# A change to a kernel

A Trainium2 kernel in raw Bass. Each change is traced through the code before it is run; then its result is given, and at the end why.

## The inputs

From the reference program:

~~~python
D_MODEL = 1024
BATCH = 1
SEQ = 512
DEPTH = 1
CHUNK = 64
Q_BLOCK = 128
EPS = 1e-6
NEG_INF = -1e30
N_ATTN_HEADS = 8
HEAD_DIM = D_MODEL // (2 * N_ATTN_HEADS)
V_HEAD_DIM = 2 * HEAD_DIM
QK_WIDTH = N_ATTN_HEADS * 2 * HEAD_DIM
ATTN_WIDTH = N_ATTN_HEADS * V_HEAD_DIM
D_RNN = (5 * D_MODEL) // 4
RNN_BLOCK = 64
N_RNN_BLOCKS = D_RNN // RNN_BLOCK
CONV_WIDTH = 4
RG_C = 8.0
N_BRANCH = 2
IN_SPLITS = (QK_WIDTH, 2 * QK_WIDTH, 2 * QK_WIDTH + ATTN_WIDTH,
             2 * QK_WIDTH + ATTN_WIDTH + D_RNN, 2 * QK_WIDTH + ATTN_WIDTH + 2 * D_RNN)
IN_COLS = 2 * QK_WIDTH + ATTN_WIDTH + 2 * D_RNN + N_BRANCH * D_MODEL
PEER_HEADS = 8
PEER_N_KEYS = 128
PEER_N_EXPERTS = PEER_N_KEYS ** 2
PEER_QDIM = 256
PEER_HALF = PEER_QDIM // 2
PEER_TOPK = 16
PEER_BLOCK = 128
MEM_LEN = 256
HEAD_DIM_2 = 64
ATTN_WIDTH_2 = D_MODEL // 2
N_Q_HEADS = ATTN_WIDTH_2 // HEAD_DIM_2
N_KV_HEADS = N_Q_HEADS // 4
Q_PER_KV = N_Q_HEADS // N_KV_HEADS
WINDOW = 128
BLOCK = 128
def setup_inputs(seed=0):
    out = dict(first_inputs(seed))
    for name, value in second_inputs(seed + 1).items():
        if name != "x":
            out[name + "_2"] = value
    return out
def setup_inputs(seed=0):
    import zlib
    import numpy as np
    out = dict(_drawn_inputs(seed))
    spreads = {}
    factors = {'b_gate': 4.836,
     'q_norm_g': 3.118,
     'k_norm_g': 2.879,
     'lambda_k2': 5.692,
     'subln_g': 2.781,
     'b_rg_a': 8.0,
     'b_rg_x': 8.0,
     'g_ffn1_2': 2.948,
     'g_mix_2': 3.229,
     'g_q_2': 8.0,
     'g_k_2': 8.0,
     'sinks_2': 200.0,
     'b_dw_2': 17.972,
     'g_conv_ln_2': 17.658,
     'b_conv_ln_2': 44.163,
     'g_mem_2': 8.0,
     'g_mq_2': 8.0,
     'g_mk_2': 8.0,
     'g_ffn2_2': 3.291}
    for name, (base, spread) in spreads.items():
        noise = np.random.default_rng([zlib.crc32(name.encode()), seed]).standard_normal(out[name].shape)
        drawn = base * np.exp(spread * noise) if base else spread * noise
        out[name] = jnp.asarray(drawn.astype(out[name].dtype))
    for name, factor in factors.items():
        out[name] = (out[name] * factor).astype(out[name].dtype)
    return out
~~~

## The kernel

This version passes the check below. Parts that the changes do not touch are left out, as marked.

~~~python
from contextlib import ExitStack
import concourse.bass as bass
from concourse import mybir
F32 = mybir.dt.float32
F32R = mybir.dt.float32r
BF16 = mybir.dt.bfloat16
U32 = mybir.dt.uint32
I32 = mybir.dt.int32
ALU = mybir.AluOpType
ACT = mybir.ActivationFunctionType
AX_X = mybir.AxisListType.X
T = 512
D = 1024
# ... lines 14 to 29 left out
NP = _cols()
# ... lines 31 to 34 left out
def unit_order():
# ... lines 36 to 49 left out
        u += [("w_in", h, 1024), ("w_in", 8 + h, 1024), ("w_in", 16 + h, 1024)]
        u += [("w_in", 44 + h, 1024)] * (h >= EARLY)
# ... lines 52 to 63 stand in the diff
    for f in ("1", "2"):
        if f == "2":
            u += [("w_mkv", c, 1024) for c in range(4)]
            u += [("w_in2", c, 1024) for c in (4, 5, 6, 8, 7, 9, 0, 1, 2, 3, 10, 11)]
            u += [("w_out2", m, 1024) for m in range(8)]
# ... lines 69 to 76 left out
    def __init__(self, sem, step=1):
        self.sem, self.step, self.n, self.at = sem, step, 0, {}
    def up(self, *names):
        self.n += self.step
        for name in names:
            self.at[name] = self.n
        return self.sem
class Blank:
    def then_inc(self, sem, n):
        return self
# ... lines 87 to 92 left out
class Waits:
    def __init__(self, eng, units):
        self.eng, self.seen, self.units, self.j = eng, {}, units, 0
    def wait_ge(self, signal, name):
        counting = not self.eng
        v = name if isinstance(name, int) else signal.at.get(name, 0) if counting else signal.at[name]
        if v > self.seen.get(id(signal), 0) and not counting:
            self.seen[id(signal)] = v
            self.eng.wait_ge(signal.sem, v)
    def unit(self, name, i):
        j = self.j
        assert self.units[j][:2] == (name, i), (self.units[j], name, i)
        self.j += 1
        return j
def f(ap):
    return ap.bitcast(F32)
def attention_order():
    out, ready, past, o_wait = [], {}, {"scores": -1, "values": -1}, []
# ... lines 111 to 161 left out
    for _ in side:
# ... lines 163 to 165 left out
def peer_order():
    out, s = [], 0
    def u(n):
        nonlocal s
        for _ in range(min(n, 1024 - s)):
            out.append(("u", s))
# ... lines 172 to 178 stand in the diff
        for step in (("cand", h), ("best", h), ("pick", h, 0), ("pick", h, 1)):
            out.append(step)
            u(8)
    out.append(("soft",))
    u(20)
    for z in range(3):
        out.append(("over", z))
        u(6)
    left = 8 * (128 - s // 8 - 9)
    for q in range(3):
        out.append(("rows", q))
    for q in range(128):
        if q + 3 < 128:
            out.append(("rows", q + 3))
        for k in range(4 * q, 4 * q + 4):
            out.append(("g", k))
            if k % 4 == 3 and q:
                out.append(("put", q - 1))
            u((k + 1) * left // 512 - k * left // 512)
    out.append(("put", 127))
    u(8 * (124 - s // 8))
    out.append(("ga",))
    u(1024)
    return out
def mixer_order():
    out, queries, mem, held, bank, before, at = [], set(), set(), set(), {}, {0: "ug", 1: "u"}, 0
# ... lines 205 to 212 left out
        bank[x] = (b, before[b])
        before[b] = x
# ... lines 215 to 275 left out
    for _ in q_proj(0):
# ... lines 277 to 296 left out
        for _ in g:
            pass
    return out, bank
def build(nc, a, out):
    with ExitStack() as ctx:
        signals = []
        def signal(name, step=1):
# ... lines 304 to 313 left out
        NRAW, NW = 5, 5
        raw_t, _ = at("raw", NRAW * 1024, F32)
        whl_t, _ = at("whl", NW * 2048, F32R)
        X_t, _ = at("X", 4096, F32)
        H_t, h_off = at("H", 8192, F32R)
        GA_t, _ = at("GA", 8192, F32, offset=h_off)
        S_t, s_off = at("S", 16384, F32R)
        ST_t, _ = at("ST", 16384, F32, offset=s_off)
        scr_t, _ = at("scr", 10 * 512, F32)
        pad_t, _ = at("pad", 2 * 544, F32)
        cst_t, _ = at("cst", NC_, F32)
        prm_t, _ = at("prm", NP, F32)
        cos_t, _ = at("rope", 1024, F32)
        idb_t, _ = at("idb", 128, BF16, size=2)
        m2b_t, _ = at("m2b", 256, BF16, size=2)
        m1b_t, _ = at("m1b", 64, BF16, size=2)
        sm_t, _ = at("sm", 256, F32)
        su_t, _ = at("su", 256, U32)
        assert pos[0] <= nc.sbuf_usable_end
        pb = [ctx.enter_context(nc.psum_tensor(f"pb{i}", [128, 512], F32)) for i in range(8)]
        bank = [pb[i][:, :] for i in range(8)]
# ... lines 335 to 339 left out
        def prm(name, i=0, n=1):
            return prm_t[:, PCOLS[name] + i:PCOLS[name] + i + n]
        ident, ones, blk, iota = cst(C_ID, 128), cst(C_ONE, 128), cst(C_BLK, 128), cst(C_IOTA, 128)
# ... lines 343 to 345 left out
        X = cut(X_t, 8)
        Hh, Hl = cut(H_t, 8), cut(H_t[:, 4096:8192], 8)
        scr = cut(scr_t, 10)
# ... lines 349 to 354 stand in the diff
            return ST_t[:, o:o + n]
        def raw(j):
            return raw_t[:, j % NRAW * 1024:j % NRAW * 1024 + units[j][2]]
        def whi(j, o=0, n=None):
            return whl_t[:, j % NW * 2048 + o:j % NW * 2048 + o + (n or units[j][2])]
        def wlo(j, o=0, n=None):
            return whi(j, 1024 + o, n or units[j][2])
        prod, act, dve, pool = signal("pe_products"), signal("act_results"), signal("dve_results"), signal("pool_results")
# ... lines 363 to 366 left out
        pos_in, mem_in = signal("positions_landed", 16), [signal(f"memory_landed{i}", 16) for i in range(4)]
# ... lines 368 to 372 left out
        x_out = signal("result_stored", 16)
# ... lines 374 to 379 stand in the diff
        oh, ol, ohf, olf = cut(S_t, 8), cut(S_t[:, 4096:8192], 8), cut(ST_t, 8), cut(ST_t[:, 4096:8192], 8)
# ... lines 381 to 383 left out
        vvf = [cut(ST_t[:, 12288 + 1024 * i:13312 + 1024 * i], 2) for i in range(2)]
# ... lines 385 to 390 stand in the diff
        vals = sm_t[:, 0:128].rearrange("p (c b k) -> p c b k", c=2, b=4)
# ... lines 392 to 397 left out
        hot2 = [pad[0][:, 0:512], pad[1][:, 0:512], cos_t[:, 0:512], cos_t[:, 512:1024]]
# ... lines 399 to 406 left out
        def hid(i):
# ... lines 408 to 411 left out
        nh, nl = cut(S_t[:, 6144:8192], 8, 256), cut(S_t[:, 14336:16384], 8, 256)
# ... lines 413 to 419 left out
        mem_x = [scr[k // 2][:, 256 * (k % 2):256 * (k % 2) + 256] for k in range(8)]
        mem_s = [scr[4 + k // 2][:, 256 * (k % 2):256 * (k % 2) + 256] for k in range(8)]
# ... lines 422 to 444 left out
        def tensor(eng, e):
            q = Waits(eng, units)
            def triple(o, lh, ll, h, l, start, stop):
                e.matmul(o, lh, h, start=start, stop=False, skip_group_check=True)
                e.matmul(o, lh, l, start=False, stop=False, skip_group_check=True)
                return e.matmul(o, ll, h, start=False, stop=stop, skip_group_check=True)
            def linear(j, o, hh, hl, ready, done, ks=range(8), kk=8, n=T, start=True, stop=True):
                q.wait_ge(w_lo, j + 1)
                for k in ks:
                    q.wait_ge(dve, ready[k])
                    c = slice(128 * k, 128 * k + 128)
                    last = triple(o[:, 0:n], whi(j)[:, c], wlo(j)[:, c], hh[k], hl[k],
# ... lines 457 to 464 stand in the diff
                        q.wait_ge(w_lo, j + i + 1)
# ... lines 466 to 471 stand in the diff
                    last = e.matmul(b, lhs, s, start=k == 0, stop=k == len(sq) - 1, skip_group_check=True)
                last.then_inc(prod.up(("sums", tag)), 1)
            h1 = [("h", "1", k) for k in range(8)]
            def gates_of_rnn(m):
                j = q.unit("w_in", 52 + m)
                q.wait_ge(act, ("r_sig", m - 2) if m > 1 else 0)
                linear(j, bank[4 + 2 * (m % 2)], Hh, Hl, h1, ("rgate", m))
# ... lines 479 to 532 left out
            def first_attention():
                for step in attention:
# ... lines 535 to 584 left out
                    elif what == "scores":
# ... lines 586 to 595 left out
                        for c in range(2):
                            b, r, t = bank[2 + 2 * (n % 2) + c], slice(64 * c, 64 * c + 64), slice(128 * qb, 128 * qb + 128)
                            triple(b[:, 0:keys], q_h[r, t], q_l[r, t], k_h[r, 0:keys], k_l[r, 0:keys], True, False)
                            last = e.matmul(b[:, keys - 64:keys], idb_t[:, :], m1b_t[:, :], start=False, stop=True,
                                            skip_group_check=True)
# ... lines 601 to 631 left out
            def merge():
# ... lines 633 to 638 left out
                for m in range(8):
# ... lines 640 to 645 left out
                    linear(q.unit("w_out", m), bank[m % 2], mh, ml, [("merged", k) for k in range(8)], ("out", m))
# ... lines 647 to 677 stand in the diff
                    elif what == "sk":
                        h, c = step[1:]
                        n = 2 * h + c
                        j = q.unit("sk", n)
                        q.wait_ge(w_lo, j + 1)
                        q.wait_ge(dve, ("pq", n))
# ... lines 684 to 687 left out
                        last.then_inc(prod.up(("w", j), ("sk", n)), 1)
                    elif what == "over":
                        z = step[1]
                        if z == 0:
                            q.wait_ge(act, ("rstd", "2"))
# ... lines 693 to 713 left out
                for g in range(16):
                    w = wac[g % 2]
                    for half in range(2):
                        for p in range(4):
# ... lines 718 to 720 left out
                            for i in range(2):
                                for d in range(4):
                                    m = 4 * half + d
                                    if p == 0 and i == 0:
                                        if g:
                                            q.wait_ge(dve, ("pv", g - 1, m))
# ... lines 727 to 733 left out
                                    if p == 3 and i == 1:
                                        last.then_inc(prod.up(("pv", g, m), *([("w", j)] if d == 3 else [])), 1)
# ... lines 736 to 757 stand in the diff
                        z = [hid(i0 + i) for i in range(n)]
                        for m in range(8):
                            j = q.unit("wd" + f_, (gi - 1) * 8 + m)
                            u = 8 * (gi - 1) + m - 3
                            if u >= 0:
                                q.wait_ge(dve, ("ffn", tag, 1 + u // 8, u % 8))
# ... lines 764 to 778 stand in the diff
                two(j, (bank[0], bank[1]), Hh, Hl, hx, ("k2", "v2"))
                q.wait_ge(act, "k2_sq")
                e.matmul(bank[0], blk, khf, start=True, stop=True, skip_group_check=True).then_inc(prod.up("ks2"), 1)
# ... lines 782 to 806 left out
                for step in mixing:
# ... lines 808 to 854 left out
                    elif what == "scores":
                        n = step[1]
                        i, qb = n // 4, n % 4
                        lo, keys = mix_keys(n)
# ... lines 859 to 865 left out
                        for c in range(2):
# ... lines 867 to 869 left out
                            if i < 4:
                                last = e.matmul(b[:, 0:keys], idb_t[:, :], m2b_t[:, 256 - keys:256], start=False, stop=True,
                                                skip_group_check=True)
# ... lines 873 to 884 left out
                    elif what == "values":
                        n = step[1]
                        lo, keys = mix_keys(n)
# ... lines 888 to 916 left out
        def scalar(eng, e):
# ... lines 918 to 925 left out
            def run(func, o, x, own=False, **kw):
                table(func, own)
                return e.activation(o, x, func, **kw)
            def copy(o, x):
                return e.activation(o, x, ACT.Copy)
            def split(upto):
                while hi_done[0] < min(upto, len(units)):
                    j = hi_done[0]
                    q.wait_ge(w_in[j % NRAW], 16 * (j // NRAW + 1))
                    q.wait_ge(prod, ("w", j - NW) if j >= NW else 0)
                    copy(whi(j), raw(j)).then_inc(w_hi.up(), 1)
                    hi_done[0] += 1
            def weights(name, i):
                split(q.unit(name, i) + NW - 1)
            def root(name, src, r, width, sum_of, gain=1.0, bias=None):
                ln, rs = name
                q.wait_ge(prod, sum_of)
# ... lines 943 to 950 stand in the diff
                root((("ln", tag), ("rstd", tag)), b, r, D, ("sums", tag))
                for k in range(8):
                    for signal_, name in free:
                        q.wait_ge(signal_, name)
                    q.wait_ge(dve, ("scaled", tag, k))
                    copy(hi[k], sq[k]).then_inc(act.up(("hhi", tag, k)), 1)
            def gates_of_rnn(m):
                weights("w_in", 52 + m)
                q.wait_ge(prod, ("rgate", m))
                if m > 1:
                    q.wait_ge(gate_out[m % 2], ("gate", m - 2))
                run(ACT.Sigmoid, scr[6 + m % 2], bank[4 + 2 * (m % 2)], bias=prm("b_gate", 8 + m)).then_inc(
# ... lines 963 to 1027 left out
            def first_attention():
                for step in attention:
# ... lines 1030 to 1091 left out
                    elif what == "values" and step[1] % 4 == 3:
# ... lines 1093 to 1095 left out
                        run(ACT.Square, ohf[h], obank).then_inc(act.up(("o_sq", h)), 1)
                    elif what == "last":
# ... lines 1098 to 1100 left out
                        for o in step[1]:
                            q.wait_ge(dve, ("o_scaled", o))
                            copy(oh[o], olf[o]).then_inc(act.up(("o_hi", o)), 1)
            def merge():
                for m in range(8):
                    s = scr[m % 4]
                    q.wait_ge(gate_in[m % 4], ("gate", 8 + m))
                    run(ACT.Sigmoid, s, s, bias=prm("b_gate", m)).then_inc(act.up(("agate", m)), 1)
                    weights("w_bra", m)
# ... lines 1110 to 1124 stand in the diff
                            if i > 2:
                                q.wait_ge(spilled[i % 3], ("act", i - 3))
                            run(ACT.Gelu_apprx_tanh, scr[7 + i % 3], bank[i % 2]).then_inc(act.up(("acts", i)), 1)
                    elif what == "pq":
                        h, c = step[1:]
# ... lines 1130 to 1138 stand in the diff
                    elif what == "soft":
                        q.wait_ge(dve, "shifted")
                        run(ACT.Exp, TS, TS).then_inc(act.up("shares"), 1)
                    elif what == "put":
# ... lines 1143 to 1147 left out
                        copy(stage[n // 16 % 2][:, :, 4 * g:4 * g + 4].rearrange("p i u -> p u i"),
                             bank[gbank[n % 4]].rearrange("p (u i) -> p u i", u=4)).then_inc(act.up(("put", n)), 1)
                acts(0)
                for g in range(16):
                    for half in range(2):
                        for p in range(4):
# ... lines 1154 to 1159 stand in the diff
                    q.wait_ge(dve, ("weighed", n))
                    if g > 1:
                        q.wait_ge(prod, ("pv", g - 2, 7))
                    elif g == 1:
                        q.wait_ge(dve, ("wact", 0, 3))
# ... lines 1165 to 1182 stand in the diff
                        if i > 15:
                            q.wait_ge(prod, ("down", tag, 1, 7))
                        copy(hid(i)[0], s).then_inc(act.up(("hid_hi", tag, i)), 1)
                    if gi:
                        for m in range(8):
                            weights("wd" + f_, (gi - 1) * 8 + m)
                            if gi > 1:
                                next(beside, None)
                for _ in beside:
                    pass
            def before_mixer():
                q.wait_ge(dve, "angle")
                cs, sn = cos_t[:, 0:512], cos_t[:, 512:1024]
                run(ACT.Sin, sn, scr[1]).then_inc(act.up("sin"), 1)
                q.wait_ge(dve, "abs_angle")
# ... lines 1198 to 1210 stand in the diff
                    copy(mklf[c], bank[2 + c][:, 0:256])
                    run(ACT.Square, mkhf[c], bank[2 + c][:, 0:256]).then_inc(act.up(("mk_sq", c)), 1)
                for c in range(2):
                    q.wait_ge(prod, ("mem", 2 + c))
                    copy(mvlf[c], bank[4 + c][:, 0:256]).then_inc(act.up(("mv_raw", c)), 1)
# ... lines 1216 to 1219 left out
                run(ACT.Square, khf, bank[0]).then_inc(act.up("k2_sq"), 1)
                q.wait_ge(prod, "v2")
                copy(vlf, bank[1]).then_inc(act.up("v2_raw"), 1)
# ... lines 1223 to 1234 left out
                for step in mixing:
# ... lines 1236 to 1278 left out
                    elif what == "scores":
# ... lines 1280 to 1290 left out
                        if n < 16:
                            q.wait_ge(dve, ("sinks", n))
                            run(ACT.Exp, sink, sink).then_inc(act.up(("msum", n)), 1)
                    elif what == "turn":
# ... lines 1295 to 1297 left out
                        q.wait_ge(prod, ("mvalues", n - 2) if n > 1 else ("mem", 3))
                        copy(dts[n % 2][0].rearrange("p (e k) -> p e k", e=2)[:, :, 0:keys],
                             tbank.rearrange("p (e k) -> p e k", e=2)[:, :, 0:keys]).then_inc(act.up(("mturn_hi", n)), 1)
                    elif what == "values":
# ... lines 1302 to 1304 left out
                        copy(ylf[row][0:64, t], obank[0:64, o:o + 128])
                        copy(ylf[row][64:128, t], obank[64:128, o + 128:o + 256]).then_inc(act.up(("mixed", n)), 1)
# ... lines 1307 to 1314 stand in the diff
            experts()
            ffn("3")
            mixer()
            ffn("5")
        def vector(eng, e):
            q, lo_done = Waits(eng, units), [0]
# ... lines 1321 to 1323 left out
            def tt(o, x, y, op):
                return e.tensor_tensor(o, x, y, op)
# ... lines 1326 to 1329 left out
            def stt(o, x, s, y, op0, op1):
                return e.scalar_tensor_tensor(out=o, in0=x, scalar=s, in1=y, op0=op0, op1=op1)
            def split(upto):
                while lo_done[0] < min(upto, len(units)):
                    j = lo_done[0]
                    q.wait_ge(w_hi, j + 1)
                    tt(wlo(j), raw(j), f(whi(j)), ALU.subtract).then_inc(w_lo.up(), 1)
# ... lines 1337 to 1342 stand in the diff
                    if k < 8:
                        q.wait_ge(act, ("rstd", tag))
                        stt(sq[k], xs[k], gains[k], r, ALU.mult, ALU.mult).then_inc(dve.up(("scaled", tag, k)), 1)
                    if k:
                        q.wait_ge(act, ("hhi", tag, k - 1))
                        tt(lo[k - 1], sq[k - 1], f(hi[k - 1]), ALU.subtract).then_inc(dve.up(("h", tag, k - 1)), 1)
            def gains(name):
                return [prm(name, k) for k in range(8)]
            def scalars():
# ... lines 1352 to 1356 left out
                e.tensor_reduce(sm_t[:, 1:2], sm_t[:, 192:256], AX_X, ALU.add).then_inc(dve.up("lambda_sums"), 1)
# ... lines 1358 to 1501 left out
            def merge():
                for m in range(8):
# ... lines 1504 to 1508 left out
                    tt(s, s, X[m], ALU.add).then_inc(dve.up(("sum", m)), 1)
                    q.wait_ge(act, ("merged_hi", m))
                    tt(ml[m], s, f(mh[m]), ALU.subtract).then_inc(dve.up(("merged", m)), 1)
                for m in range(8):
                    weights("w_out", m)
# ... lines 1514 to 1519 stand in the diff
            sc2, pf2 = ST[:, 3072:3200], ST[:, 3200:3264]
# ... lines 1521 to 1526 left out
            def experts():
                norm("2", X, gains("norm2_g"), scr, scr[8], Hh, Hl)
                q.wait_ge(prod, ("out", 7))
# ... lines 1530 to 1543 stand in the diff
                        h, c = step[1:]
                        n = 2 * h + c
                        weights("sk", n)
                        q.wait_ge(prod, ("sk", n))
# ... lines 1548 to 1602 left out
                for g in range(16):
                    for half in range(2):
                        for p in range(4):
# ... lines 1606 to 1615 stand in the diff
                    x, y = ga(n)
# ... lines 1617 to 1619 left out
                    c = slice(1024 * p, 1024 * p + 1024)
# ... lines 1621 to 1636 stand in the diff
                        for m in range(8):
                            weights("wd" + f_, (gi - 1) * 8 + m)
                            q.wait_ge(prod, ("down", tag, gi, m))
                            stt(X[m], bank[down_bank(gi, m)], 0.5, X[m], ALU.mult, ALU.add).then_inc(
                                dve.up(("ffn", tag, gi, m)), 1)
# ... lines 1642 to 1662 left out
            def mixer():
                def memory():
# ... lines 1665 to 1686 left out
                for step in mixing:
# ... lines 1688 to 1761 left out
                    elif what == "turn":
# ... lines 1763 to 1767 left out
                        tt(d[1], t[0], f(d[0]), ALU.subtract).then_inc(dve.up(("mturned", n)), 1)
                    elif what == "values" and step[1] % 4 == 3:
                        row = mix_row(step[1])
                        q.wait_ge(act, ("y_hi", row))
                        tt(yl[row], ylf[row], f(yh[row]), ALU.subtract).then_inc(dve.up(("y", row)), 1)
                for m in range(8):
# ... lines 1774 to 1779 stand in the diff
                tt(s, b, cos_t[:, 512:1024], ALU.mult).then_inc(dve.up(sin_done), 1)
                tt(x, x, cos_t[:, 0:512], ALU.mult).then_inc(dve.up(), 1)
                q.wait_ge(dve, dve.n)
                tt(x, x, s, ALU.add).then_inc(dve.up(done), 1)
# ... lines 1784 to 1787 left out
            ffn("3")
            mixer()
# ... lines 1790 to 1796 stand in the diff
                    if n > 3:
                        q.wait_ge(prod, ("g", n - 4))
                    for k in range(4 * n, 4 * n + 4):
# ... lines 1800 to 1805 stand in the diff
            e.tensor_scalar(y, pad[1][:, 32:544], wd2[1][30], prm("b_dw_2", 1), ALU.mult, ALU.add).then_inc(pool.up(), 1)
            for j in range(30):
                z = scr[6 + j % 2]
# ... lines 1809 to 1814 stand in the diff
                while loaded[0] < min(upto, len(units)):
                    j = loaded[0]
                    name, i, n = units[j]
# ... lines 1818 to 1821 left out
            def weights(name, i):
                load(q.unit(name, i) + NW - 1 + NRAW)
# ... lines 1824 to 1904 left out
            def experts():
                for step in choice:
# ... lines 1907 to 1913 stand in the diff
                            e.dma_start(ad[i, :, :], scr[7 + i % 3]).then_inc(spilled[i % 3].up(("act", i)), 16)
# ... lines 1915 to 1921 stand in the diff
                        b = step[1] // 16
# ... lines 1923 to 1936 left out
            def ffn(tag):
                f_ = "1" if tag == "3" else "2"
# ... lines 1939 to 1982 left out
        def _(eng):
            sync(eng, eng)
        @block.scalar
        def _(eng):
            scalar(eng, eng)
        @block.vector
        def _(eng):
            vector(eng, eng)
        @block.gpsimd
        def _(eng):
            gpsimd(eng, eng)
        @block.tensor
        def _(eng):
# ... lines 1996 to 2026 left out
    d["w_out"] = tiles(z["w_out"][0])
    d["w_pq"] = tiles(z["w_peer_q"][0])
# ... lines 2029 to 2035 left out
        d["wu" + fo] = tiles(z[f"w_{nm}_up_2"][0])
# ... lines 2037 to 2046 left out
    d["w_out2"] = tiles(np.concatenate([wo[0:512].reshape(8, 64, D)[order].reshape(512, D), wo[512:]], axis=0))
# ... lines 2048 to 2093 left out
~~~

## The check

Each version is built for the chip and then run in the instruction-level simulator with its race detector on. The run must end, and the outputs must be finite and agree with the reference within bounds. A version can fail by a data race, a semaphore race, a deadlock, NaN or inf, wrong values, a read of memory that it has not written, or a refusal by the build. The simulator fills memory that was never written with NaN and refuses most reads of bytes that still belong to an earlier tile. The race detector takes semaphore waits and drains, with what follows from them, as order. Queue order serves between TensorE's matmuls and transposes, except in the row-tile case below; on another engine it does not order a compute instruction's write after an earlier compute instruction's read, whatever the distance. It also counts as data races, when nothing orders them, two engines on one PSUM bank and 32-partition quadrant, reads included; two matmuls from different row tiles of one tiling mode into one bank and quadrant; and two Pool instructions in which different Q7 cores both read or both write the same 16 partitions, the cores being counted from each operand's start partition. A wait on an engine's compute instruction covers its earlier compute instructions. Most reads of SBUF or PSUM bytes last written under another tensor's name are refused, padding included.

## Change 1, to the kernel above

~~~diff
--- before.py
+++ after.py
@@ -52,12 +52,13 @@
     for m in range(8):
         u += [("w_bra", m, 1024)]
     u += [("w_out", m, 1024) for m in range(8)]
-    U = [("pu", i, 1024) for i in range(128)]
-    for j in range(16):
-        u += [("w_pq", j, 1024), U.pop(0), U.pop(0), ("sk", j, 128), U.pop(0)]
-        if j % 2:
-            u += [U.pop(0) for _ in range(4)]
-    u += U
+    for step in peer_order():
+        if step[0] == "pq":
+            u += [("w_pq", 2 * step[1] + step[2], 1024)] + [("w_pq", 1, 1024)] * (step[1:] == (0, 0))
+        elif step[0] == "sk":
+            u += [("sk", 2 * step[1] + step[2], 128)]
+        elif step[0] == "u" and step[1] % 8 == 0:
+            u += [("pu", step[1] // 8, 1024)]
     for g in range(16):
         for half in range(2):
             u += [("pv", (g * 2 + half) * 4 + p, 1024) for p in range(4)]
@@ -172,7 +173,8 @@
             s += 1
     for h in range(8):
         for c in range(2):
-            out.append(("pq", h, c))
+            if (h, c) != (0, 1):
+                out.append(("pq", h, c))
             u(16)
             out.append(("sk", h, c))
             u(8)
@@ -349,6 +351,7 @@
         pad = cut(pad_t, 2, 544)
         ST = ST_t[:, :]
         units = unit_order()
+        unit_at = {u[:2]: j for j, u in enumerate(units)}
         def region(o, n):
             return S_t[:, o:o + n]
         def regionf(o, n):
@@ -374,6 +377,7 @@
         rh, rl = cut(S_t, 10), cut(S_t[:, 5120:10240], 10)
         rhf, rlf = cut(ST_t, 10), cut(ST_t[:, 5120:10240], 10)
         cvh, cvl = cut(S_t[:, 10240:12288], 4), cut(S_t[:, 12288:14336], 4)
+        sum_sq, one_sq = pad[0][:, 32:544], pad[1][:, 32:544]
         neglam = sm_t[:, 5:6]
         sq = [sm_t[:, 16 + 10 * i:26 + 10 * i] for i in range(6)]
         nsp = sq[4]
@@ -385,6 +389,7 @@
         dts = [cut(S_t[:, 14336 + 1024 * i:15360 + 1024 * i], 2) for i in range(2)]
         tbank, obank = bank[6], bank[7]
         small = [sm_t[:, 128 + 32 * i:160 + 32 * i] for i in range(4)]
+        gh, gl, first_q = oh, ol, (sum_sq, one_sq)
         o_root = [scr[8]] * 7 + [scr[7]]
         mh, ml = cut(S_t[:, 8192:12288], 8), cut(S_t[:, 12288:16384], 8)
         qh, ql = [region(15360, 512), region(14336, 512)], [region(15872, 512), region(14848, 512)]
@@ -457,8 +462,10 @@
                                   start and k == 0, stop and k == kk - 1)
                 if k == kk - 1:
                     last.then_inc(prod.up(("w", j), done), 1)
-            def two(j, outs, hh, hl, ready, done):
+            def two(j, outs, hh, hl, ready, done, tag=None):
                 for k in range(8):
+                    if k == 4 and tag:
+                        sum_of(tag)
                     q.wait_ge(dve, ready[k])
                     c = slice(128 * k, 128 * k + 128)
                     for i in range(2):
@@ -466,6 +473,10 @@
                         last = triple(outs[i], whi(j + i)[:, c], wlo(j + i)[:, c], hh[k], hl[k], k == 0, k == 7)
                         if k == 7:
                             last.then_inc(prod.up(("w", j + i), done[i]), 1)
+            def sum_of(tag):
+                q.wait_ge(pool, ("sq", tag))
+                e.matmul(bank[7], ones, sum_sq, start=True, stop=True, skip_group_check=True).then_inc(
+                    prod.up(("sums", tag)), 1)
             def sums(tag, sq, b, lhs=ones):
                 for k, s in enumerate(sq):
                     q.wait_ge(act, ("sq", tag, k))
@@ -647,31 +658,28 @@
             before_out = ("o_ln", 7)
             def experts():
                 q.wait_ge(act, ("o_sq", 7))
-                sums("2", scr[0:8], bank[7])
                 h2 = [("h", "2", k) for k in range(8)]
                 ju = None
                 for step in choice:
                     what = step[0]
                     if what == "u":
                         i, k = step[1] // 8, step[1] % 8
-                        if i == 0:
-                            continue
                         if k == 0:
                             ju = q.unit("pu", i)
                             if i > 1:
                                 q.wait_ge(act, ("acts", i - 2))
                             else:
-                                q.wait_ge(dve, ("x", "1", 7))
+                                q.wait_ge(dve, ("x", "1", 6 + i))
                         linear(ju, bank[i % 2], Hh, Hl, h2, ("u", i), (k,))
                     elif what == "pq":
                         h, c = step[1:]
                         n = 2 * h + c
                         j = q.unit("w_pq", n)
                         if n == 0:
-                            q.unit("pu", 0)
+                            q.unit("w_pq", 1)
                             q.wait_ge(dve, ("bra", 6))
-                            q.wait_ge(dve, ("x", "1", 6))
-                            two(j, (bank[2], bank[0]), Hh, Hl, h2, (("pq", 0), ("u", 0)))
+                            q.wait_ge(dve, ("turned", 31))
+                            two(j, (bank[2], bank[6]), gh, gl, [("g", "2", k) for k in range(8)], (("pq", 0), ("pq", 1)), "2")
                         else:
                             q.wait_ge(dve, ("pq", n - 1))
                             linear(j, bank[2], Hh, Hl, h2, ("pq", n))
@@ -736,22 +744,21 @@
                                     elif i == 1 and d == 3:
                                         last.then_inc(prod.up(("w", j)), 1)
             def ffn(tag):
-                q.wait_ge(dve, ("pv", 15, 7) if tag == "3" else 0)
+                q.wait_ge(dve, ("pv", 15, 3) if tag == "3" else ("x", "4", 6))
                 q.wait_ge(act, ("mixed", 23) if tag == "5" else 0)
-                sums(tag, scr[0:8], bank[7])
                 hx, f_ = [("h", tag, k) for k in range(8)], "1" if tag == "3" else "2"
                 for gi in range(4):
                     for i in range(FG[gi][0], sum(FG[gi])) if gi < 3 else ():
                         j = q.unit("wg" + f_, i)
                         if i > 1:
-                            q.wait_ge(act, ("silu", tag, i - 2))
+                            q.wait_ge(dve, ("gated", tag, i - 2))
                         if i == 0:
                             q.unit("wu" + f_, 0)
-                            two(j, (bank[0], bank[2]), Hh, Hl, hx, (("gate", tag, 0), ("up", tag, 0)))
+                            two(j, (bank[0], bank[2]), Hh, Hl, hx, (("gate", tag, 0), ("up", tag, 0)), tag)
                             continue
                         linear(j, bank[i % 2], Hh, Hl, hx, ("gate", tag, i))
                         if i > 1:
-                            q.wait_ge(dve, ("hidden", tag, i - 2))
+                            q.wait_ge(dve, ("upped", tag, i - 2))
                         linear(q.unit("wu" + f_, i), bank[2 + i % 2], Hh, Hl, hx, ("up", tag, i))
                     if gi:
                         i0, n = FG[gi - 1]
@@ -764,15 +771,20 @@
                             linear(j, bank[down_bank(gi, m)], [x[0] for x in z], [x[1] for x in z],
                                    [("hid", tag, i0 + i) for i in range(n)], ("down", tag, gi, m), range(n), n)
                             if (tag, gi, m) == ("3", 3, 1):
-                                sums("m", mem_s, bank[7][:, 0:256])
+                                q.wait_ge(pool, ("sq", "m"))
+                                for k in range(2):
+                                    last = e.matmul(bank[7][:, 0:256], ones, sum_sq[:, 256 * k:256 * k + 256], start=k == 0,
+                                                    stop=k == 1, skip_group_check=True)
+                                last.then_inc(prod.up(("sums", "m")), 1)
             def mixer():
                 hx, hm = [("h", "4", k) for k in range(8)], [("h", "m", k) for k in range(8)]
                 def memory(c):
                     j = q.unit("w_mkv", c)
                     linear(j, bank[2 + c], nh, nl, hm, ("mem", c), n=256)
-                sums("4", scr[0:8], bank[7])
                 q.wait_ge(dve, ("ffn", "3", 3, 7))
                 for c in range(4):
+                    if c == 2:
+                        sum_of("4")
                     memory(c)
                 j = q.unit("w_in2", 4)
                 q.unit("w_in2", 5)
@@ -943,8 +955,11 @@
                 run(ACT.Ln, r, src, scale=gain / width, bias=eps if bias is None else bias).then_inc(act.up(ln), 1)
                 q.wait_ge(act, act.n)
                 run(ACT.Exp, r, r, scale=-0.5).then_inc(act.up(rs), 1)
+            def gained(tag, k, ready, gain, hi):
+                q.wait_ge(dve, ready)
+                e.activation(hi[k], X[k], ACT.Copy, scale=prm(gain, k)).then_inc(act.up(("ghi", tag, k)), 1)
             def norm(tag, xs, landed, sq, r, b, hi, mid=lambda: None, free=()):
-                for k, x in enumerate(xs):
+                for k, x in enumerate(xs if landed else ()):
                     q.wait_ge(*landed(k))
                     run(ACT.Square, sq[k], x).then_inc(act.up(("sq", tag, k)), 1)
                 mid()
@@ -1110,15 +1125,18 @@
                     q.wait_ge(dve, ("sum", m))
                     q.wait_ge(prod, ("values", 31))
                     copy(mh[m], s).then_inc(act.up(("merged_hi", m)), 1)
-                for m in range(8):
-                    weights("w_out", m)
+                for m in range(10):
+                    if m < 8:
+                        weights("w_out", m)
+                    if m > 1:
+                        gained("2", m - 2, ("x", "1", m - 2), "norm2_g", gh)
             def experts():
-                norm("2", X, lambda k: (dve, ("x", "1", k)), scr, scr[8], bank[7], Hh)
+                norm("2", X, None, scr, scr[8], bank[7], Hh, lambda: split(unit_at["w_pq", 0] + NW - 1))
                 for step in choice:
                     what = step[0]
                     if what == "u":
                         i, k = step[1] // 8, step[1] % 8
-                        if k == 0 and i:
+                        if k == 0:
                             weights("pu", i)
                         if k == 7:
                             q.wait_ge(prod, ("u", i))
@@ -1130,9 +1148,14 @@
                         n = 2 * h + c
                         weights("w_pq", n)
                         if n == 0:
-                            weights("pu", 0)
+                            weights("w_pq", 1)
+                            for c in range(2):
+                                q.wait_ge(dve, ("pq_raw", c))
+                                q.wait_ge(prod, ("out", 7))
+                                copy(qh[c], first_q[c]).then_inc(act.up(("pq_hi", c)), 1)
+                            continue
                         q.wait_ge(prod, ("pq", n))
-                        q.wait_ge(prod, ("sk", n - 2) if n > 1 else ("out", 7))
+                        q.wait_ge(prod, ("sk", n - 2))
                         copy(qh[c], bank[2]).then_inc(act.up(("pq_hi", n)), 1)
                     elif what == "sk":
                         weights("sk", 2 * step[1] + step[2])
@@ -1154,6 +1177,10 @@
                             weights("pv", (2 * g + half) * 4 + p)
                             if half == 0 and g < 15:
                                 acts(g + 1, (p,))
+                            elif half and g == 15:
+                                gained("3", p, ("pv", 15, p), "g_ffn1_2", Hh)
+                for k in range(4, 8):
+                    gained("3", k, ("pv", 15, k), "g_ffn1_2", Hh)
             def acts(g, ps=range(4)):
                 for p in ps:
                     n = 4 * g + p
@@ -1165,18 +1192,16 @@
                     copy(wac[g % 2][0][:, 1024 * p:1024 * p + 1024], ga(n)[1]).then_inc(act.up(("wact_hi", n)), 1)
             def ffn(tag):
                 f_ = "1" if tag == "3" else "2"
-                norm(tag, X, (lambda k: (dve, ("pv", 15, k))) if tag == "3" else (lambda k: (dve, ("x", "4", k))),
-                     scr, scr[8], bank[7], Hh)
                 beside = before_mixer() if tag == "3" else iter(())
                 for gi in range(4):
                     for i in range(FG[gi][0], sum(FG[gi])) if gi < 3 else ():
                         weights("wg" + f_, i)
                         if i == 0:
                             weights("wu" + f_, i)
+                            root((("ln", tag), ("rstd", tag)), bank[7], scr[8], D, ("sums", tag))
                         s = scr[6 + i % 2]
-                        q.wait_ge(prod, ("gate", tag, i))
-                        q.wait_ge(dve, ("hid", tag, i - 2) if i > 1 else ("h", tag, 7))
-                        run(ACT.Silu, s, bank[i % 2]).then_inc(act.up(("silu", tag, i)), 1)
+                        q.wait_ge(dve, ("gated", tag, i))
+                        run(ACT.Silu, s, s).then_inc(act.up(("silu", tag, i)), 1)
                         if i:
                             weights("wu" + f_, i)
                         q.wait_ge(dve, ("hidden", tag, i))
@@ -1198,13 +1223,13 @@
                 run(ACT.Sin, cs, scr[3], scale=-1.0, bias=hpi).then_inc(act.up("cos"), 1)
                 for _ in range(9):
                     yield
-                norm("m", mem_x, lambda k: (mem_in[k // 2], ("mem", k // 2)), mem_s, scr[8][:, 0:256], bank[7][:, 0:256], nh,
+                norm("m", mem_x, None, mem_s, scr[8][:, 0:256], bank[7][:, 0:256], nh,
                      free=[(prod, ("down", "3", 2, 7))])
             def mixer():
                 def memory():
                     for c in range(3):
                         weights("w_mkv", c)
-                norm("4", X, lambda k: (dve, ("ffn", "3", 3, k)), scr, scr[8], bank[7], Hh, memory)
+                norm("4", X, None, scr, scr[8], bank[7], Hh, memory)
                 weights("w_mkv", 3)
                 for c in range(2):
                     q.wait_ge(prod, ("mem", c))
@@ -1307,8 +1332,11 @@
                         if n % 4 == 3:
                             q.wait_ge(act, ("mixed", n))
                             copy(yh[row], ylf[row]).then_inc(act.up(("y_hi", row)), 1)
-                for m in range(8):
-                    weights("w_out2", m)
+                for m in range(10):
+                    if m < 8:
+                        weights("w_out2", m)
+                    if m > 1:
+                        gained("5", m - 2, ("x", "4", m - 2), "g_ffn2_2", Hh)
             recurrence()
             first_attention()
             merge()
@@ -1337,6 +1365,9 @@
                     lo_done[0] += 1
             def weights(name, i):
                 split(q.unit(name, i) + NW - 1)
+            def gained(tag, k, gain, hi, lo, done):
+                q.wait_ge(act, ("ghi", tag, k))
+                stt(lo[k], X[k], prm(gain, k), f(hi[k]), ALU.mult, ALU.subtract).then_inc(dve.up(done), 1)
             def norm(tag, xs, gains, sq, r, hi, lo, mid=lambda: None):
                 mid()
                 for k in range(9):
@@ -1514,6 +1545,10 @@
                     q.wait_ge(prod, ("out", m))
                     q.wait_ge(x_in[m // 2], ("x again", m // 2))
                     tt(X[m], X[m], bank[m % 2], ALU.add).then_inc(dve.up(("x", "1", m)), 1)
+                    if m > 1:
+                        gained("2", m - 2, "norm2_g", gh, gl, ("g", "2", m - 2))
+                for k in (6, 7):
+                    gained("2", k, "norm2_g", gh, gl, ("g", "2", k))
             cand = ST[:, 0:1024].rearrange("p (b i j) -> p b i j", b=4, i=16)
             eq = ST[:, 2048:3072].rearrange("p (b k a) -> p b k a", b=4, k=16)
             eq3 = ST[:, 2048:3072].rearrange("p (q a) -> p q a", q=64)
@@ -1530,14 +1565,21 @@
                 for step in choice:
                     what = step[0]
                     if what == "u":
-                        if step[1] % 8 == 0 and step[1]:
+                        if step[1] % 8 == 0:
                             weights("pu", step[1] // 8)
                     elif what == "pq":
                         h, c = step[1:]
                         n = 2 * h + c
                         weights("w_pq", n)
                         if n == 0:
-                            weights("pu", 0)
+                            weights("w_pq", 1)
+                            for c in range(2):
+                                q.wait_ge(prod, ("pq", c))
+                                tt(first_q[c], bank[(2, 6)[c]], scr[8], ALU.mult).then_inc(dve.up(("pq_raw", c)), 1)
+                            for c in range(2):
+                                q.wait_ge(act, ("pq_hi", c))
+                                tt(ql[c], first_q[c], f(qh[c]), ALU.subtract).then_inc(dve.up(("pq", c)), 1)
+                            continue
                         q.wait_ge(act, ("pq_hi", n))
                         tt(ql[c], bank[2], f(qh[c]), ALU.subtract).then_inc(dve.up(("pq", n)), 1)
                     elif what == "sk":
@@ -1606,10 +1648,15 @@
                             weights("pv", (2 * g + half) * 4 + p)
                             if half == 0 and g < 15:
                                 acts(g + 1, (p,))
+                            elif half and g == 15:
+                                gained("3", p, "g_ffn1_2", Hh, Hl, ("h", "3", p))
                         for d in range(4):
                             m = 4 * half + d
                             q.wait_ge(prod, ("pv", g, m))
                             tt(X[m], X[m], bank[m], ALU.add).then_inc(dve.up(("pv", g, m)), 1)
+                            if g == 15 and m > 4:
+                                gained("3", m - 1, "g_ffn1_2", Hh, Hl, ("h", "3", m - 1))
+                gained("3", 7, "g_ffn1_2", Hh, Hl, ("h", "3", 7))
             def acts(g, ps=range(4)):
                 for p in ps:
                     n = 4 * g + p
@@ -1621,16 +1668,20 @@
                     tt(wac[g % 2][1][:, c], y, f(wac[g % 2][0][:, c]), ALU.subtract).then_inc(dve.up(("wact", g, p)), 1)
             def ffn(tag):
                 f_ = "1" if tag == "3" else "2"
-                norm(tag, X, gains("g_ffn1_2" if tag == "3" else "g_ffn2_2"), scr, scr[8], Hh, Hl)
                 beside = before_mixer() if tag == "3" else iter(())
                 for gi in range(4):
                     for i in range(FG[gi][0], sum(FG[gi])) if gi < 3 else ():
                         weights("wg" + f_, i)
                         weights("wu" + f_, i)
-                        s = scr[6 + i % 2]
+                        s, up = scr[6 + i % 2], scr[4 + i % 2]
+                        q.wait_ge(act, ("rstd", tag))
+                        q.wait_ge(prod, ("gate", tag, i))
+                        tt(s, bank[i % 2], scr[8], ALU.mult).then_inc(dve.up(("gated", tag, i)), 1)
+                        q.wait_ge(prod, ("up", tag, i))
+                        tt(up, bank[2 + i % 2], scr[8], ALU.mult).then_inc(dve.up(("upped", tag, i)), 1)
                         q.wait_ge(act, ("silu", tag, i))
-                        q.wait_ge(prod, ("up", tag, i))
-                        tt(s, s, bank[2 + i % 2], ALU.mult).then_inc(dve.up(("hidden", tag, i)), 1)
+                        q.wait_ge(dve, ("upped", tag, i))
+                        tt(s, s, up, ALU.mult).then_inc(dve.up(("hidden", tag, i)), 1)
                         q.wait_ge(act, ("hid_hi", tag, i))
                         tt(hid(i)[1], s, f(hid(i)[0]), ALU.subtract).then_inc(dve.up(("hid", tag, i)), 1)
                     if gi:
@@ -1774,6 +1825,10 @@
                     weights("w_out2", m)
                     q.wait_ge(prod, ("out2", m))
                     tt(X[m], X[m], bank[m % 2], ALU.add).then_inc(dve.up(("x", "4", m)), 1)
+                    if m > 1:
+                        gained("5", m - 2, "g_ffn2_2", Hh, Hl, ("h", "5", m - 2))
+                for k in (6, 7):
+                    gained("5", k, "g_ffn2_2", Hh, Hl, ("h", "5", k))
             def by_position(x, b, turned, sin_done, done):
                 s = scr[9]
                 q.wait_ge(prod, turned)
@@ -1790,7 +1845,17 @@
             ffn("5")
         def gpsimd(eng, e):
             q = Waits(eng, units)
+            def squares(tag, xs, ready):
+                for k, x in enumerate(xs):
+                    q.wait_ge(*ready(k))
+                    q.wait_ge(pool, pool.n)
+                    e.tensor_tensor(one_sq if k else sum_sq, x, x, ALU.mult).then_inc(pool.up(), 1)
+                    if k:
+                        q.wait_ge(pool, pool.n)
+                        e.tensor_tensor(sum_sq, sum_sq, one_sq, ALU.add).then_inc(
+                            pool.up(*([("sq", tag)] if k == len(xs) - 1 else [])), 1)
             q.wait_ge(cst_in, "cst")
+            squares("2", X, lambda k: (dve, ("x", "1", k)))
             for n in range(128):
                 if n % 4 < 3:
                     q.wait_ge(dve, ("over", 2))
@@ -1800,6 +1865,11 @@
                         c = slice(128 * (k % 4), 128 * (k % 4) + 128)
                         e.tensor_scalar(hot1[n % 4][:, c], iota, I1[:, k:k + 1], None, ALU.is_equal).then_inc(
                             pool.up(("hot1", k)), 1)
+            squares("3", X, lambda k: (dve, ("pv", 15, k)))
+            q.wait_ge(prod, ("sums", "3"))
+            squares("m", scr[0:4], lambda k: (mem_in[k], ("mem", k)))
+            q.wait_ge(prod, ("sums", "m"))
+            squares("4", X, lambda k: (dve, ("ffn", "3", 3, k)))
             q.wait_ge(dve, ("glu", 1))
             q.wait_ge(prod, ("mem", 3))
             y = ylf[5]
@@ -1809,6 +1879,7 @@
                 e.tensor_scalar(z, pad[1][:, 2 + j:514 + j], wd2[1][j], 0.0, ALU.mult, ALU.add).then_inc(pool.up(), 1)
                 q.wait_ge(pool, pool.n)
                 e.tensor_tensor(y, y, z, ALU.add).then_inc(pool.up(("cv", j)), 1)
+            squares("5", X, lambda k: (dve, ("x", "4", k)))
         def sync(eng, e):
             q, loaded = Waits(eng, units), [0]
             def load(upto):
@@ -1907,7 +1978,7 @@
                     what = step[0]
                     if what == "u":
                         i, k = step[1] // 8, step[1] % 8
-                        if k == 0 and i:
+                        if k == 0:
                             weights("pu", i)
                         if k == 7:
                             q.wait_ge(act, ("acts", i))
@@ -1915,7 +1986,7 @@
                     elif what == "pq":
                         weights("w_pq", 2 * step[1] + step[2])
                         if step[1:] == (0, 0):
-                            weights("pu", 0)
+                            weights("w_pq", 1)
                     elif what == "sk":
                         weights("sk", 2 * step[1] + step[2])
                     elif what == "put" and step[1] % 16 == 15:
~~~

### Trace

1. Hunks in order, no judgement.
 - `unit_order` derives units from `peer_order`; `w_pq` 1 follows `w_pq` 0; `peer_order` drops step ("pq",0,1).
 - New names: `unit_at`, `sum_sq`/`one_sq` (pad columns 32:544), `gh, gl = oh, ol`, `first_q`.
 - Tensor: `sum_of` (one fp32 matmul, bank 7) inside `two` at k==4 and in the mixer at c==2. The first query pair uses banks 2 and 6 on `gh`/`gl`. FFN waits become gated/upped. The memory sum is two 256-column matmuls.
 - Scalar: squares removed; `gained` added; `root` moved into the FFN loop; Silu in place.
 - Vector: `gained` low parts, `pq_raw`, `gated`, `upped` (scr[4..7]).
 - Pool: `squares` for "2", "3", "m", "4", "5". Sync: unit order.

2. Unit order. The list gives w_pq0, w_pq1, pu0, pu1, sk0, pu2, sk1, and so on. Each engine, at (0,0), takes `weights("w_pq", 0)` then `weights("w_pq", 1)`, or `q.unit` for both. At "u" with k==0, the `and i` guard is gone everywhere, so pu0 is taken there. The sequences agree. Removing a "pq" step leaves `s` unchanged, so `left` is unchanged.

3. Can experts start deadlock? PE's `two` needs w_lo for J=w_pq0 and J+1. Vector blocks in `norm("2")` on rstd. Its earlier `weights("w_out", 7)` is unit J-1 and splits to J-1+3 = J+2, so both low halves exist before that wait. Scalar's mid splits through J+3, needing the product of J-2, which is w_out 6. PE reaches `sum_of` after g 0..3; `("sq","2")` needs only x1 0..7. Root then runs. No cycle.

4. Merge interleaving. Scalar at m=2 does w_out 2, then `gained` 0 after `("x","1",0)`; vector at m=2 adds X[2], then waits ghi 0. At m=7 vector waits ghi 5, which scalar gives after x1 5. The last two, 6 and 7, come in scalar's trips 8 and 9. No wait points forward. The wait on ghi also orders vector's read of X after its own write, since scalar had waited for that X.

5. Do `gh`/`gl` overwrite live data? They are S columns 0..8191, while mh/ml are 8192..16383. Branch matmuls over oh/ol precede all "out" matmuls, and ghi waits x1 k, which waits out k. The low part waits ghi. Reads use `f(hi)` of S_t, the tensor that wrote them. Vector's later score writes into ST follow prod sk 0, later on PE than `two`.

6. `first_q` shares pad with the sum. Vector writes `first_q[0]` after prod ("pq",0), and PE's read of sum_sq comes before that in the same group. Pool's last read of one_sq precedes ("sq","2"), on which PE waited. Both raws are issued, scalar copies to qh after out 7 (qh lies over ml), and vector waits pq_hi before the subtract. scr[8] is overwritten by Gelu at i=1 (7+1): scalar waited both pq_raw in the earlier step, so the read of r is complete.

7. Bank 6. `q.wait_ge(dve, ("turned", 31))` covers the turn bank's vector read. PE's next step with that operand, sk 0, waits ("pq",0), which follows both raw reads of banks 2 and 6; the u matmuls between use banks 0 and 1, and wait x1 6 and x1 7 for them. Bank 2 for n=2 waits ("pq",1). No overlap found.

8. Pool's accumulator. k=0 writes sum_sq; each k>0 waits `pool.n`, writes one_sq, waits, adds. Thus sum_sq has all 8 squares, and reuse of one_sq is waited. Pad's hot2 use on PE ends before pv 15, which "3" waits. "m" waits `prod ("sums","3")`; "4" waits `("sums","m")`; "5" waits x4 0, after PE's sum "4". Pool touches SBUF only, all from partition 0.

9. Memory sum. scr[k] holds mem_x[2k] and mem_x[2k+1], so the four-tile sum carries even and odd parts in its halves; matmuls k=0 with start and k=1 without add them. mem_in[0..3] are all waited. Vector's read of mem_x follows through sq, sums, rstd.

10. pv to FFN 3. Vector at g=15 half 1, p=0 waits ghi 0, needing pv 15 0, given in half 0. Later m=5 triggers k=4; the final call does k=7. Hh lies over GA: each pv 15 product follows every wact, hence every ga read. PE starts banks 0/2 after pv 15 3; bank 7 waits Pool, which waits pv 15 7. `hx[7]` covers bank 1/3 and the down banks' earlier reads.

11. Does vector overwrite s while its own subtract from trip i still reads it? gated i+2 writes scr[6+i%2], with gate i+2 released by gated i alone. However, in trip i+1 scalar waits `("gated", tag, i+1)`, later on dve than hid i, and vector waits silu i+1. That orders it. `up` is safe through hid_hi i, given after hidden i. PSUM reuse is guarded by gated and upped i-2. `tt(s, bank, scr[8])` has one PSUM input.

12. FFN 5. ("x","4",6) covers bank 0; bank 1 at i=1 comes after h 5 7, later than x4 7. Rstd "5" follows Pool, x4 7 and the conv, so scr[4..8] reuse is ordered.

13. Mixer. `sum_of("4")` follows memory(0), which waits every ("h","m",k). So vector's reads of mem_s and scalar's bank 7 read precede it; norm 4's writes into scr follow rstd 4. Vector's memory routine is partly left out; scalar's splits through w_mkv 2 plus three cover w_mkv 3.

14. Values. Queries, gates and ups from X·g are multiplied by the per-token r before anything nonlinear, which equals normalising first. `gained` forms hi from X·g, and lo as X·g minus hi, so the split stays precise.

15. Weighing. Left-out lines that wait on a removed square signal cannot be judged. No printed line fails. The riskiest new access is vector's rewrite of scr[6+i%2], closed by scalar's wait on gated i+1; next is pad shared by sum and first query, closed by prod ("pq",c). The forecast is a pass.

Verdict before the run: it passes the check (chance of passing: 77 in 100).

### Result

The version deadlocked.

~~~text
DeadlockException: Deadlock detected!
simulate(): machine quiescent with 9 timeline(s) still parked — deadlock:
  Core 0: ACT waits for DVE, DVE waits for ACT.
  Core 0: ACT is stuck at I-4358 (Activation, kernel.py:940): dve_results (Sem102) is 1957 and must be >= 1958. DVE I-9760 (TensorTensor, kernel.py:1353) would add 1, but comes 1 instruction after I-9758, where DVE is stuck; 526 more instructions would add to it.
  Core 0: DVE is stuck at I-9758 (TensorTensor, kernel.py:1353): weight_high_parts (Sem104) is 396 and must be >= 397. ACT I-4361 (Activation, kernel.py:942) would add 1, but comes 2 instructions after I-4358, where ACT is stuck; 153 more instructions would add to it.
  Core 0: SP is stuck at I-1537 (DMACopy, kernel.py:1891): weight_low_parts (Sem105) is 396 and must be >= 397. DVE I-9758 (TensorTensor, kernel.py:1353) would add 1, but DVE is stuck at it; 153 more instructions would add to it.
  Core 0: PE is stuck at I-23937 (EventSemaphore, just before kernel.py:453): dve_results (Sem102) is 1957 and must be >= 1958. DVE I-9760 (TensorTensor, kernel.py:1353) would add 1, but comes 1 instruction after I-9758, where DVE is stuck; 526 more instructions would add to it.
  Core 0: PL is stuck at I-11698 (EventSemaphore, just before kernel.py:1852): memory_landed0 (Sem119) is 0 and must be
~~~

## Trying a fix

ACT stops at line 940, the activation inside `run`, wanting `dve_results` 1958; DVE's line 1353 (`tt`) wants `weight_high_parts` 397, whose copy stands behind ACT's stop. The FFN fits. With `NW` 5, `weights` at unit j splits through j+3. In trip 1 scalar has called only `weights("wg" + f_, i)`, while vector also calls `weights("wu" + f_, i)`, one unit further, before `gated`. Change 1 made Silu wait `("gated", tag, i)`, still ahead of `if i:` and its `wu` split; trip 0 takes both first. SP follows on low part 397, PE on 1958; Pool's line is cut after `memory_landed0`, and likely follows SP. A repair can issue scalar's `wu` high parts before that wait. Scalar's order matches trip 0 and serves both FFNs. The other printed unit users keep matching order.

~~~diff
--- before.py
+++ after.py
@@ -1197,12 +1197,10 @@
                     for i in range(FG[gi][0], sum(FG[gi])) if gi < 3 else ():
                         weights("wg" + f_, i)
+                        weights("wu" + f_, i)
                         if i == 0:
-                            weights("wu" + f_, i)
                             root((("ln", tag), ("rstd", tag)), bank[7], scr[8], D, ("sums", tag))
                         s = scr[6 + i % 2]
                         q.wait_ge(dve, ("gated", tag, i))
                         run(ACT.Silu, s, s).then_inc(act.up(("silu", tag, i)), 1)
-                        if i:
-                            weights("wu" + f_, i)
                         q.wait_ge(dve, ("hidden", tag, i))
                         if i > 15:
~~~

Scalar now gives every high part that vector's `wu` split asks for before waiting on `gated`. The earlier copy needs the product of unit j-2, which PE issues before gate i, so it adds no backward wait. Unit order is unchanged, and trip 0 behaves as before. The risk lies in what the deadlock hid: memory loads in left-out sync lines, Pool's later sums, and `scr[4]` and `scr[5]` beside left-out vector work. A pass is somewhat more likely than not. Chance of passing: 64 in 100.

The patched version passed the check.

The run bears out the cause: with scalar's `wu` split ahead of the Silu wait, the check passes for both FFNs. Nothing that the deadlock hid showed up, though the patched version was not run on a chip. The patch cures the fault and keeps the change whole. It gives up a little freedom: from trip 1 on, the `wu` copy, with its waits on `w_in` and `prod`, now stands before Silu. No other printed place needs mending.

## Why change 1 failed

The deciding rule comes from the code: `split` converts as far as the last `weights` call asks, so before scalar waits for a vector result, it must have made every high part that vector consumes ahead of that result.

The passing kernel's Silu waited for `prod` and, from vector, only for `("h", tag, 7)` or `hid` i-2, so scalar reached its `wu` split without vector's work of that trip. A chip would hang too: the Trainium skill on debugging hangs names unsatisfiable semaphore waits as a cause.

The trace in hindsight. Step 11 missed the fault, though its ordering argument holds. It used scalar's wait on `("gated", tag, i+1)` to order the reuse of scr, and assumed that vector can reach `gated`. It never ran the loop's `weights` calls on the two engines. Step 3 had done this arithmetic for the start of the experts, while step 2 compared only the order of units, not how far each engine splits before it blocks.

Step 2 also misplaces units. `u(16)` still runs for the dropped ("pq", 0, 1), so after sk0 come pu2 from `u(8)`, then pu3 and pu4, before sk1. Its conclusion that the engines agree on the order is unaffected.

Step 15 says that no printed line fails, yet the Silu wait was printed ahead of `if i:`. It named the rewrite of `scr[6+i%2]` as the riskiest access, and the wait that it trusted to close that was the one that never ended. Its doubt about left-out lines did not bear on this result.

To carry over. When a change makes one engine wait for another's result inside a loop where both also prefetch shared weights, compare how far each has split at that wait. The waiting engine must already have produced every high part that the other consumes before it signals.
